# A change to a kernel

A Trainium2 kernel in raw Bass. Each change is traced through the code before it is run; then its result is given, and at the end why.

## The inputs

From the reference program:

~~~python
D_MODEL = 1024
BATCH = 1
SEQ = 512
DEPTH = 2
DEC_BATCH = 8
DEC_SEQ = 1
PAST_LEN = 4096
PAGE_SIZE = 128
N_MIXERS = 2
N_RET_LAYERS = (DEPTH + N_MIXERS - 1) // N_MIXERS
N_GDN_LAYERS = DEPTH // N_MIXERS
RET_HEADS = 4
RET_DK = D_MODEL // RET_HEADS
RET_DV = 2 * RET_DK
RET_IN = 2 * RET_HEADS * RET_DK + 2 * RET_HEADS * RET_DV
RET_CHUNK = 64
ROPE_BASE = 10000.0
GDN_HEADS = 8
GDN_DK = 128
GDN_DV = 128
GDN_QKV = GDN_HEADS * (2 * GDN_DK + GDN_DV)
GDN_IN = GDN_QKV + GDN_HEADS * GDN_DV + 2 * GDN_HEADS
CONV_W = 4
GDN_CHUNK = 64
D_FF = 2816
EPS = 1e-6
kernel_name = 'retention_gdn_macaron_decode_step'
_drawn_inputs = setup_inputs
def setup_inputs(seed: int = 0) -> dict:
    key = jax.random.key(seed)
    ks = jax.random.split(key, 17)
    f32 = jnp.float32
    def nrm(k, shape, scale):
        return jax.random.normal(k, shape, f32) * scale
    x_prompt = nrm(ks[0], (BATCH, SEQ, D_MODEL), 1.0)
    x_sample = nrm(ks[1], (DEC_BATCH, DEC_SEQ, D_MODEL), 1.0)
    state_ret = nrm(ks[2], (N_RET_LAYERS, DEC_BATCH, RET_HEADS, RET_DK, RET_DV), 1.0)
    state_gdn = nrm(ks[3], (N_GDN_LAYERS, DEC_BATCH, GDN_HEADS, GDN_DK, GDN_DV), 0.5)
    state_gdn_conv = nrm(ks[4], (N_GDN_LAYERS, DEC_BATCH, CONV_W - 1, GDN_QKV), 1.0)
    norm_g = 1.0 + nrm(ks[5], (DEPTH, 3, D_MODEL), 0.05)
    ffn_gu = nrm(ks[6], (DEPTH, 2, D_MODEL, 2 * D_FF), D_MODEL ** -0.5)
    ffn_down = nrm(ks[7], (DEPTH, 2, D_FF, D_MODEL), D_FF ** -0.5)
    ret_w_in = nrm(ks[8], (N_RET_LAYERS, D_MODEL, RET_IN), D_MODEL ** -0.5)
    ret_w_out = nrm(ks[9], (N_RET_LAYERS, RET_HEADS * RET_DV, D_MODEL), (RET_HEADS * RET_DV) ** -0.5)
    gdn_w_in = nrm(ks[10], (N_GDN_LAYERS, D_MODEL, GDN_IN), D_MODEL ** -0.5)
    gdn_conv_w = nrm(ks[11], (N_GDN_LAYERS, CONV_W, GDN_QKV), CONV_W ** -0.5)
    gdn_a_log = jnp.log(jax.random.uniform(ks[12], (N_GDN_LAYERS, GDN_HEADS), f32, 1.0, 16.0))
    dt = jnp.exp(jax.random.uniform(ks[13], (N_GDN_LAYERS, GDN_HEADS), f32, math.log(1e-3), math.log(1e-1)))
    gdn_dt_bias = dt + jnp.log(-jnp.expm1(-dt))
    gdn_norm_w = 1.0 + nrm(ks[14], (N_GDN_LAYERS, GDN_DV), 0.05)
    gdn_w_out = nrm(ks[15], (N_GDN_LAYERS, GDN_HEADS * GDN_DV, D_MODEL), (GDN_HEADS * GDN_DV) ** -0.5)
    final_g = 1.0 + nrm(ks[16], (D_MODEL,), 0.05)
    return {'x_prompt': x_prompt, 'x_sample': x_sample, 'state_ret': state_ret, 'state_gdn': state_gdn,
            'state_gdn_conv': state_gdn_conv, 'norm_g': norm_g, 'ffn_gu': ffn_gu, 'ffn_down': ffn_down,
            'ret_w_in': ret_w_in, 'ret_w_out': ret_w_out, 'gdn_w_in': gdn_w_in, 'gdn_conv_w': gdn_conv_w,
            'gdn_a_log': gdn_a_log, 'gdn_dt_bias': gdn_dt_bias, 'gdn_norm_w': gdn_norm_w,
            'gdn_w_out': gdn_w_out, 'final_g': final_g}
def setup_inputs(seed=0):
    import zlib
    import numpy as np
    out = dict(_drawn_inputs(seed))
    spreads = {}
    factors = {'gdn_norm_w': 2.707}
    for name, (base, spread) in spreads.items():
        noise = np.random.default_rng([zlib.crc32(name.encode()), seed]).standard_normal(out[name].shape)
        drawn = base * np.exp(spread * noise) if base else spread * noise
        out[name] = __import__('jax').numpy.asarray(drawn.astype(out[name].dtype))
    for name, factor in factors.items():
        out[name] = (out[name] * factor).astype(out[name].dtype)
    return out
~~~

## The kernel

This version passes the check below. Parts that the changes do not touch are left out, as marked.

~~~python
from contextlib import ExitStack
import concourse.bass as bass
from concourse import mybir
F32 = mybir.dt.float32
F32R = mybir.dt.float32r
ALU = mybir.AluOpType
ACT = mybir.ActivationFunctionType
P = 128
D, SEQ, DEC = 1024, 512, 8
KT = D // P
NTOK = SEQ + DEC
HALF = NTOK // 2
# ... lines 13 to 15 left out
SLOT = 16 * P
RH, RK, RV = 4, 256, 512
RET_SCALE = RK ** -0.5
RING = 4
LOW = 32
# ... lines 21 to 26 left out
    def did(self, name):
        assert self.names[self.seen % len(self.names)] == name, (name, self.names[self.seen % len(self.names)])
        self.seen += 1
        return 1
RET_T = Steps("p0 p1 p23 k01 v0 v1 v2 k23 v3 vs o0 o1 o2 o3 s0 s1 n "
              "b0 b1 b2 b3 q0 q1 b4 b5 q2 q3 b6 b7 q4 q5 q6 q7 ns")
RET_V = Steps("q k pt0 pt1 pt23 k01 k23 vlo ro u0 u1 on0 u2 u3 y0 lo0 on1 u4 u5 y1 lo1 on2 u6 u7 y2 lo2 on3 "
              "os ossq rs osn ys2 yh2 yl2 y3 ys yh lo3 yl")
RET_A = Steps("v0 v1 v2 v3 vs o0 sq0 o1 sq1 o2 sq2 o3 sq3 s0 s1 root "
# ... lines 36 to 39 left out
GH, GG, GC, LV = 8, 4, 4, 6
GDN_SLOTS, GDN_UNITS = 10, 24
GDN_SLOT_DONE = [0, 2, 4, 6, 8, 10, 12, 14, 16, 20, 24]
TAPS = 4
U_LEN = TAPS - 1 + SEQ + TAPS * DEC
C_LEN = U_LEN - (TAPS - 1)
# ... lines 46 to 59 stand in the diff
                        out += [f"os{GC * p + b}" for b in early[l]]
# ... lines 61 to 68 stand in the diff
PRE_T = Steps("cw ba tb bcol blast smp")
PRE_V = Steps("wg cw pk bf ba y m d di z w p0 p1 p2 p3 p4 p5 p6 l r sp a bcol cdl kd beb sma smb eab")
# ... lines 71 to 73 left out
SPREAD_AFTER = {12: [0], 13: [1, 2, 3], 14: [4, 5, 6, 7]}
GDN_T = Steps(" ".join([
# ... lines 76 to 93 stand in the diff
    def __init__(self, kind, slots, units, cols, norm, index):
        self.per_slot, self.per_unit = max(slots, units) // slots, max(slots, units) // units
        self.kind, self.slots, self.units, self.cols, self.norm, self.index = kind, slots, units, cols, norm, index
# ... lines 97 to 100 left out
def plan():
# ... lines 102 to 113 left out
    slot, unit, part = 0, KT, KT
    for n, ph in enumerate(phases):
        ph.slot0, ph.unit0, ph.part0 = slot, unit, part
        slot, unit = slot + ph.slots, unit + ph.units
        part += max(ph.slots, ph.units)
        ph.next_cols = phases[n + 1].cols if n + 1 < len(phases) else 0
# ... lines 120 to 130 left out
def build(nc, a, outs):
    with ExitStack() as ctx:
        def sb(name, shape, dt=F32, stack=ctx):
            return stack.enter_context(nc.sbuf_tensor(name, shape, dt))
# ... lines 135 to 140 left out
        wh = sb("wh", [P, 2, SLOT], F32R)
        wl = sb("wl", [P, 2, SLOT], F32R)
# ... lines 143 to 146 left out
        eps = sb("eps", [P, 1])
        ssq = sb("ssq", [P, NTOK])
        sq = sb("sq", [P, 2, NTOK])
        rinv = sb("rinv", [P, NTOK])
        ps = ctx.enter_context(nc.psum_tensor("ps", [P, 8, 512], F32))
        def pair(u):
            return ps[:, 2 * (u % 2):2 * (u % 2) + 2, 0:HALF]
        def halves(ap):
            return ap.rearrange("p (h t) -> p h t", h=2)
        w_landed = [sem("w_landed0"), sem("w_landed1")]
        w_high = sem("w_high")
        w_low = sem("w_low")
        parts_done = sem("parts_done")
        acc_free = sem("acc_free")
# ... lines 161 to 187 left out
        gdn_t, gdn_v, gdn_a, gdn_p = sem("gdn_t"), sem("gdn_v"), sem("gdn_a"), sem("gdn_p")
# ... lines 189 to 193 left out
        eps_set = sem("eps_set")
        rst_zero = sem("rst_zero")
# ... lines 196 to 206 left out
            return t[:].rearrange("p h n -> p (h n)")
        def gather(n):
# ... lines 209 to 214 stand in the diff
            xin = sb("xin", [P, 4, D], stack=st)
# ... lines 216 to 243 left out
        with ExitStack() as st:
            with ExitStack() as sc:
# ... lines 246 to 249 left out
                norm_w = sb("norm_w", [P, 1], stack=sc)
# ... lines 251 to 254 left out
            with ExitStack() as sc:
                sb("ffn_below", [P, FFN_WORDS], stack=sc)
                wba = sb("wba", [P, KT, 2 * GH], stack=sc)
# ... lines 258 to 263 stand in the diff
            gs = sb("gs", [P, GG, P], stack=st)
# ... lines 265 to 285 left out
            with ExitStack() as sc:
                names = "d1 d2 eb kb kd vb m mt t1 la lb u".split()
# ... lines 288 to 299 stand in the diff
        levels = [gcon[:, (3 + n) * P:(4 + n) * P] for n in range(7)]
# ... lines 301 to 380 left out
        def _(pool):
# ... lines 382 to 449 left out
            def gdn_body(ph, g):
                T, V, A, Q = GDN_T, GDN_V, GDN_A, GDN_P
# ... lines 452 to 462 left out
                pool.wait_ge(gdn_a, A("cse2", g))
# ... lines 464 to 466 left out
                    pool.dma_start(cols(outs[7][0, b]), c_out[4 + 4 * b:7 + 4 * b]).then_inc(c_stored, 16)
# ... lines 468 to 473 stand in the diff
                            pool.wait_ge(c_stored, 144 * (g + 1))
                        add(ch["d1"][:], ch["dd"][:], every(biglo), ALU.add).then_inc(gdn_p, Q.did(f"n1.{c}"))
                    for l in range(1, LV + 1):
                        for c, ch in both:
                            if l < 3:
                                pool.wait_ge(gdn_v, V(f"m0.{c}" if l == 2 else f"L.{c}", g))
                            if l > 2:
                                pool.wait_ge(gdn_t, T(f"t{l - 2}.{c}", g))
                            add(ch["lb" if l % 2 else "la"][:], ch["d1"][:], every(levels[l]), ALU.mult).then_inc(gdn_p, Q.did(f"l{l}.{c}"))
                        if l in (2, 4):
                            for b in range(GC * p + l - 2, GC * p + l):
                                pool.wait_ge(g_landed[b % RING], 32 * g + 16 * p + 16)
                                pool.wait_ge(gdn_t, T(f"r{p}", g))
                                mine = g_ring[:, b % RING]
                                add(mine, mine, heads(eab[:, 0, h0:h0 + GG, b]), ALU.mult).then_inc(gdn_p, Q.did(f"se{b}"))
                    for c, ch in both:
                        pool.wait_ge(gdn_v, V("s0" if c == 0 else f"S.{c - 1}", g))
                        add(gs2[:], gs[:], heads(cdrep[:, c, h0:h0 + GG]), ALU.mult).then_inc(gdn_p, Q.did(f"s2.{c}"))
                    for b in range(GC * p, GC * p + GC):
                        pool.wait_ge(gdn_v, V(f"sn{b}", g))
                        pool.dma_start(state(outs[6], b), g_ring[:, b % RING]).then_inc(g_stored[b % RING], 16)
                    if p == 0:
                        for b in range(RING):
# ... lines 497 to 504 stand in the diff
                if ph.kind == "gdn":
# ... lines 506 to 528 left out
        def _(pe):
# ... lines 530 to 542 left out
            def products(q, s, n_tiles, col0, step, high, low, kt0, first, last_):
                for t in range(n_tiles):
                    c = col0 + t * step
                    hi_w, lo_w = wh[:, s, c:c + P], wl[:, s, c:c + P]
                    begin, end = first and t == 0, last_ and t == n_tiles - 1
                    for w_, v, b_, e_ in ((hi_w, high, begin, False), (hi_w, low, False, False), (lo_w, high, False, end)):
                        for h in range(2):
                            m_ = nc.tensor.matmul(ps[:, 2 * q + h, 0:HALF], w_, v[:, kt0 + t, h * HALF:(h + 1) * HALF],
                                                  start=b_, stop=e_)
                return m_
# ... lines 553 to 740 left out
            def gdn_body(ph, g):
                T, V, A, Q = GDN_T, GDN_V, GDN_A, GDN_P
                h0 = g * GG
                def v(name):
                    pe.wait_ge(gdn_v, V(name, g))
                def act_(name):
                    pe.wait_ge(gdn_a, A(name, g))
                def did(m_, name):
                    m_.then_inc(gdn_t, T.did(name))
# ... lines 750 to 774 left out
                if g == 0:
# ... lines 776 to 782 stand in the diff
                def unit(n):
                    if n % 2 == 0:
                        pe.wait_ge(w_low, ph.slot0 + GDN_SLOTS * g + n // 2 + 1)
                    pe.wait_ge(acc_free, ph.unit0 + GDN_UNITS * g + n - 1)
                    in_products(n % 2, (n // 2) % 2, False, n % 2).then_inc(parts_done, 1)
                for n in range(15):
# ... lines 789 to 794 left out
                    if n in LENGTH_AFTER:
# ... lines 796 to 820 stand in the diff
                                                      gq[:, h, SEQ + b:SEQ + b + 1], start=True, stop=True)
                            did(m_, f"os{b}")
                for p in range(2):
                    both = [(2 * p + x_, 4 - 4 * x_, chain[x_]) for x_ in range(2)]
# ... lines 825 to 827 left out
                    for c, bb, ch in both:
                        at_ = slice(c * P, (c + 1) * P)
                        if p == 0 and c == 1:
                            unit(15)
                            pe.wait_ge(acc_free, ph.unit0 + GDN_UNITS * g + 16)
                        v(f"aut.{c}")
                        did(nc.tensor.matmul(ps[:, bb, :], ones[:], ch["t1"][:].rearrange("p h n -> p (h n)"), start=True, stop=True), f"br.{c}")
                        for n, src, name in ((1, gk, "kt"), (2, gv, "vt")):
                            for h in range(GG):
                                m_ = nc.tensor.transpose(ps[:, bb + n, h * P:(h + 1) * P], src[:, h, at_], ident[:])
                            did(m_, f"{name}.{c}")
# ... lines 839 to 844 stand in the diff
                        for h in range(GG):
                            m_ = nc.tensor.matmul(ps[:, bb + 1, h * P:(h + 1) * P], gk[:, h, at_], gq[:, h, at_], start=True, stop=True)
# ... lines 847 to 856 left out
                    for l in range(1, LV + 1):
                        for c, bb, ch in both:
# ... lines 859 to 861 left out
                            else:
                                v(f"a{l - 1}.{c}")
# ... lines 864 to 869 stand in the diff
                                v(f"dd.{c}")
                                act_(f"eb.{c}")
# ... lines 872 to 876 left out
                            sample_step(p, l, 1 + c % 2)
# ... lines 878 to 883 stand in the diff
                    for c, bb, ch in both:
# ... lines 885 to 890 stand in the diff
                        for h in range(GG):
                            o = ps[:, bb + 1, h * P:(h + 1) * P]
                            nc.tensor.matmul(o, gs[:, h, :], ch["eb"][:, h, :], start=True, stop=False)
# ... lines 894 to 928 stand in the diff
                    gdn_pre(ph)
# ... lines 930 to 980 left out
        def _(act):
            def split(ph, k, s, cols, done=None):
                act.wait_ge(w_landed[s], 16 * (k - s) + 32)
                if not isinstance(k, int) or k >= 2:
                    act.wait_ge(parts_done, ph.slot_done(k - 2) if done is None else done)
                nc.scalar.activation(wh[:, s, 0:cols], raw[:, s, 0:cols], ACT.Copy).then_inc(w_high, 1)
# ... lines 987 to 1069 left out
            def gdn_body(ph, g, last):
                T, V, A, Q = GDN_T, GDN_V, GDN_A, GDN_P
# ... lines 1072 to 1074 left out
                def t_(name):
                    act.wait_ge(gdn_t, T(name, g))
                def v(name):
                    act.wait_ge(gdn_v, V(name, g))
                t_("ct")
                nc.scalar.activation(c_old[:], ps[:, 6, 0:12 * 3 * DEC], ACT.Copy).then_inc(gdn_a, A.did("ctc"))
                for n in range(12):
# ... lines 1082 to 1095 left out
                    if n < 8:
                        if n == 0:
                            act.wait_ge(x_ssq, KT * ph.norm)
                        if n >= 2:
                            t_(f"ln{n - 2}")
                        act.wait_ge(gdn_a, A(f"si{n}", g))
                        nc.scalar.activation(sq[:, n % 2, :], dst[:, n % 4, :], ACT.Square).then_inc(gdn_a, A.did(f"sq{n}"))
                    if n == 9:
                        t_("ln7")
                        act.wait_ge(eps_set, 6)
                        nc.scalar.activation(halves(roots[:]), ps[0:GH, 4:6, 0:HALF], ACT.Sqrt, scale=scale_q[:, 0:1], bias=eps_q[:, 0:1])\
# ... lines 1107 to 1114 stand in the diff
                        v(f"dd.{c}")
                        copy(ch["eb"][:], bb, f"eb.{c}", ACT.Exp)
                        act.wait_ge(gdn_p, Q(f"n1.{c}", g))
                        nc.scalar.activation(ch["d1"][:], ch["d1"][:], ACT.Exp, scale=-1.0).then_inc(gdn_a, A.did(f"d1.{c}"))
                    for c, bb, ch in both:
                        v(f"n2.{c}")
# ... lines 1121 to 1126 stand in the diff
                    for l in range(1, LV + 1):
                        for c, bb, ch in both:
                            if l < LV:
# ... lines 1130 to 1132 left out
                                nc.scalar.activation(dst, none.broadcast_to([P, dst.shape[1], 2 ** l]), ACT.Copy)\
                                    .then_inc(gdn_a, A.did(f"z{l}.{c}"))
                        for c, bb, ch in both:
                            t_(f"t{l}.{c}")
                            nc.scalar.activation(blocks(flat(ch["t1"]), l, 1), blocks(ps[:, bb + 3, :], l, 1), ACT.Copy).then_inc(gdn_a, A.did(f"t{l}.{c}"))
                    for c, bb, ch in both:
                        t_(f"u.{c}")
# ... lines 1140 to 1163 stand in the diff
                    if last:
                        act.wait_ge(acc_free, ph.unit0 + GDN_UNITS * g + 16 + n + 1)
                        scaled(ph.norm, n, n % 2, False)
            for ph in phases:
# ... lines 1168 to 1192 left out
                if ph.kind == "down":
                    def body(i, last):
                        for q in range(2):
# ... lines 1196 to 1203 left out
                            nc.scalar.activation(xh[:, t, :], x[:, t, :], ACT.Copy,
                                                 scale=gains[:, bass.ds(KT * ph.norm + t, 1)]).then_inc(x_high, 1)
# ... lines 1206 to 1215 left out
        def _(dve):
            def split(ph, k, s, cols):
                dve.wait_ge(w_high, k + 1)
                nc.vector.tensor_tensor(wl[:, s, 0:cols], raw[:, s, 0:cols], wh[:, s, 0:cols].bitcast(F32),
                                        ALU.subtract).then_inc(w_low, 1)
# ... lines 1221 to 1238 left out
            def ret_body(ph, h, last):
# ... lines 1240 to 1248 left out
                V, A, T = RET_V, RET_A, RET_T
# ... lines 1250 to 1320 left out
                        nc.vector.tensor_copy(o_s[:].rearrange("p e b -> p (e b)"), ps[:, 7, 0:4 * DEC]).then_inc(ret_v, V.did("os"))
# ... lines 1322 to 1428 left out
            def gdn_body(ph, g, last):
                T, V, A, Q = GDN_T, GDN_V, GDN_A, GDN_P
# ... lines 1431 to 1434 left out
                def t_(name):
                    dve.wait_ge(gdn_t, T(name, g))
                def v(name):
                    dve.wait_ge(gdn_v, V(name, g))
                def act_(name):
                    dve.wait_ge(gdn_a, A(name, g))
                def did(m_, name):
                    m_.then_inc(gdn_v, V.did(name))
# ... lines 1443 to 1449 left out
                for n in range(12):
# ... lines 1451 to 1466 left out
                    w_ = lambda j: conv_w[:, j, (n // 4) * GH + h0 + n % 4:(n // 4) * GH + h0 + n % 4 + 1]
# ... lines 1468 to 1476 left out
                    if n == 10:
# ... lines 1478 to 1484 stand in the diff
                def gate_unit(n):
                    dve.wait_ge(parts_done, ph.part0 + GDN_UNITS * g + 12 + n + 1)
                    nc.vector.tensor_tensor(halves(gz[:, n, :]), pair(n), halves(rinv[:]), ALU.mult).then_inc(acc_free, 1)
                for n in range(3):
# ... lines 1489 to 1491 left out
                    for m in SPREAD_AFTER.get(12 + n, []):
                        t_(f"bc{m}")
                        dst = (gq, gk)[m // 4][:, m % 4, :]
                        b_ = 4 + 2 * (m % 2)
                        did(nc.vector.tensor_tensor(halves(dst), halves(dst), ps[:, b_:b_ + 2, 0:HALF], ALU.mult), f"dq{m}")
                def sample_step(p, l):
                    tt = nc.vector.tensor_tensor
                    first = GC * p
                    if l == 1:
                        t_(f"r{p}")
                        w_, at_ = wt[:, :, first:first + GC], slice(first, first + GC)
                        r_ = ps[:, 1, 0:GG * GC].rearrange("p (h b) -> p h b", h=GG)
                        did(tt(w_, r_, eab[:, 0, h0:h0 + GG, at_], ALU.mult), f"wa{p}")
                        v(f"wa{p}")
                        did(tt(w_, gv[:, :, SEQ + first:SEQ + first + GC], w_, ALU.subtract), f"wb{p}")
                        v(f"wb{p}")
                        did(tt(w_, w_, eab[:, 1, h0:h0 + GG, at_], ALU.mult), f"wc{p}")
                        v(f"wc{p}")
                    if l in (2, 4):
                        for b in range(first + l - 2, first + l):
                            t_(f"wr{b}")
                            did(tt(dg[b % 2], by_head(5 - 4 * (b % 2)), heads(gk[:, :, SEQ + b]), ALU.mult), f"kw{b}")
                            dve.wait_ge(gdn_p, Q(f"se{b}", g))
                            v(f"kw{b}")
                            did(tt(g_ring[:, b % RING], g_ring[:, b % RING], dg[b % 2], ALU.add), f"sn{b}")
                    if l in (3, 5):
                        for b in range(first + l - 3, first + l - 1):
                            t_(f"os{b}")
                            did(nc.vector.tensor_copy(gq[:, :, SEQ + b], ps[:, 5 - 4 * (b % 2), 0:GG]), f"oz{b}")
                    if l in (1, 3):
                        if l == 3:
# ... lines 1523 to 1528 stand in the diff
                    tt = nc.vector.tensor_tensor
                    hs = lambda t, c: heads(t[:, c, h0:h0 + GG])
# ... lines 1531 to 1538 left out
                    for c, bb, ch in both:
# ... lines 1540 to 1545 left out
                        did(tt(ch["kd"][:], by_head(bb + 1), hs(kdcol, c), ALU.mult), f"kd.{c}")
                        t_(f"vt.{c}")
                        did(tt(ch["vb"][:], by_head(bb + 2), heads(small[:, 6, c, h0:h0 + GG]), ALU.mult), f"vb.{c}")
                        v(f"dd.{c}")
                        did(tt(ch["d2"][:], ch["dd"][:], every(negup), ALU.add), f"n2.{c}")
                    for c, bb, ch in both:
                        t_(f"kk.{c}")
                        act_(f"d1.{c}")
                        for h in range(GG):
                            m_ = nc.vector.scalar_tensor_tensor(ch["d1"][:, h, :], by_head(bb + 3)[:, h, :], small[:, 6, c, h0 + h:h0 + h + 1],
# ... lines 1556 to 1561 left out
                    for c, bb, ch in both:
# ... lines 1563 to 1565 left out
                        act_(f"eb.{c}")
                        did(tt(ch["eb"][:], gq[:, :, c * P:(c + 1) * P], ch["eb"][:], ALU.mult), f"qd.{c}")
# ... lines 1568 to 1573 stand in the diff
                            v(f"m0.{c}" if l == 1 else f"b{l - 1}.{c}")
                            mine = blocks(flat(ch["mt"]), l, 1)
                            did(tt(mine, mine, blocks(ps[:, bb, :], l, 1), ALU.subtract), f"a{l}.{c}")
                            if l < LV:
                                t_(f"b{l}.{c}")
# ... lines 1579 to 1613 stand in the diff
                        scaled_low(ph.norm, n)
# ... lines 1615 to 1736 left out
~~~

## The check

Each version is built for the chip and then run in the instruction-level simulator with its race detector on. The run must end, and the outputs must be finite and agree with the reference within bounds. A version can fail by a data race, a semaphore race, a deadlock, NaN or inf, wrong values, a read of memory that it has not written, or a refusal by the build. The simulator fills memory that was never written with NaN and refuses most reads of bytes that still belong to an earlier tile. The race detector takes semaphore waits and drains, with what follows from them, as order. Queue order serves between TensorE's matmuls and transposes, except in the row-tile case below; on another engine it does not order a compute instruction's write after an earlier compute instruction's read, whatever the distance. It also counts as data races, when nothing orders them, two engines on one PSUM bank and 32-partition quadrant, reads included; two matmuls from different row tiles of one tiling mode into one bank and quadrant; and two Pool instructions in which different Q7 cores both read or both write the same 16 partitions, the cores being counted from each operand's start partition. A wait on an engine's compute instruction covers its earlier compute instructions. Most reads of SBUF or PSUM bytes last written under another tensor's name are refused, padding included.

## Change 1, to the kernel above

~~~diff
--- before.py
+++ after.py
@@ -46,14 +46,20 @@
 TAIL = U_LEN - SEQ
 FFN_WORDS = (2 + 2 * FT) * NTOK
 GDN_WORDS = 24560
-def pairs(before, level, late, samples=None, early={}):
+def pairs(before, level, late, samples=None, early={}, norm={}):
     out = []
     for p in range(2):
         both = (2 * p, 2 * p + 1)
-        for group in before:
-            out += [f"{n}.{c}" for c in both for n in group.split()]
+        extra = lambda at_: norm.get(at_, "").split() if p else []
+        out += extra("start")
+        for i, group in enumerate(before):
+            for c in both:
+                out += [f"{n}.{c}" for n in group.split()]
+                out += extra(f"before{i}.{c}")
         for l in range(1, LV + 1):
             for group in level:
+                if group == "a b" and l == LV:
+                    out += extra("last level")
                 for c in both:
                     out += [f"{n}{l}.{c}" for n in group.split() if not (l == LV and n in ("b", "z"))]
                     if group == "a b" and l in early and c % 2 == 0:
@@ -61,8 +67,11 @@
             if samples and l in samples:
                 out += [f"{n}{p}" for n in samples[l][0].split()]
                 out += [f"{n}{GC * p + b}" for b in samples[l][1] for n in samples[l][2].split()]
+            out += extra(f"level{l}")
         for group in late:
-            out += [f"{n}.{c}" for c in both for n in group.split()]
+            for c in both:
+                for n in group.split():
+                    out += [f"{n}.{c}"] + extra(f"{n}.{c}")
     return " ".join(out)
 def each(n, *names):
     return " ".join(f"{m}{i}" for i in range(n) for m in names)
@@ -76,18 +85,22 @@
     "ct", " ".join((f"cs{TURN_AFTER[n]} " if n in TURN_AFTER else "") + (f"ln{LENGTH_AFTER[n]} " if n in LENGTH_AFTER else "")
                    + " ".join(f"bc{m}" for m in SPREAD_AFTER.get(n, [])) for n in range(16)),
     pairs(["br kt vt kk", "qk mt"], ["t", "a b"], ["u wk", "w o s"],
-          early={3: (0,), 5: (2,)}, samples={1: ("r", (), ""), 2: ("", (0, 1), "wr"), 3: ("", (1,), "os"), 4: ("", (2, 3), "wr"), 5: ("", (3,), "os")}),
-    each(4, "nn"), each(4, "nb")]))
+          early={3: (0,), 5: (2,)}, samples={1: ("r", (), ""), 2: ("", (0, 1), "wr"), 3: ("", (1,), "os"), 4: ("", (2, 3), "wr"), 5: ("", (3,), "os")},
+          norm={"before0.2": each(4, "nnA"), "last level": each(4, "nbA"), "w.2": "hu0", "s.2": "hu1", "w.3": "hu2"}),
+    "hu3 hu4", each(4, "nnB"), "hu5 hu6 hu7", each(4, "nbB")]))
 GDN_V = Steps(" ".join([
     "uz s0", each(11, "ux", "ca", "cb", "cc", "cd"), "ri rh rl ux11 ca11 cb11 cc11 cd11", each(8, "dq"),
     pairs(["aut", "dd kb kd vb n2", "L l0 m0", "pt qd"], ["a b"], ["W S"],
           {1: ("wa wb wc", (0, 1), "dg"), 2: ("", (0, 1), "kw sn"), 3: ("", (0, 1, 2, 3), "oz"), 4: ("", (2, 3), "kw sn"),
-           5: ("", (2, 3), "oz")}).replace("oz2 oz3", "dg2 dg3", 1).replace("oz6 oz7", "dg6 dg7", 1),
-    "rn rnh rnl y0 yz0 y1 yz1 lo0 y2 yz2 lo1 y3 yz3 lo2 lo3"]))
+           5: ("", (2, 3), "oz")},
+          norm={"level4": "rnA", "level5": "rhA rlA", "last level": "yA0 yA1", "level6": "yzA0 yzA1 loA0 loA1",
+                "S.2": "xa0", "W.3": "xa1", "S.3": "xa2"}).replace("oz2 oz3", "dg2 dg3", 1).replace("oz6 oz7", "dg6 dg7", 1),
+    "xa3 xa4 rnB rhB rlB xa5 xa6 yB0 yzB0 yB1 yzB1 xa7 loB0 yB2 yzB2 loB1 yB3 yzB3 loB2 loB3"]))
 GDN_A = Steps(" ".join([
     "ctc", each(4, "si", "sq"), "si4 cse0 sq4 si5 sq5 si6 sq6 si7 sq7 si8 cse1 si9 rt si10 si11 cse2",
-    pairs(["eb d1", "d2", "mt"], ["z", "t"], ["u wk", "oc"]),
-    "sz", each(4, "nsq"), "nrt", each(4, "hi")]))
+    pairs(["eb d1", "d2", "mt"], ["z", "t"], ["u wk", "oc"],
+          norm={"start": each(4, "sqA"), "before1.3": "sz rtA", "wk.2": "hiA0 hiA1"}),
+    each(4, "sqB"), "rtB", each(4, "hiB")]))
 GDN_P = Steps(" ".join([
     pairs(["n1"], ["l"], ["s2"], {2: ("", (0, 1), "se"), 4: ("", (2, 3), "se")})]))
 class Phase:
@@ -209,6 +222,8 @@
             return one_col[:, GH - 1 - n:2 * GH - 1 - n]
         def spread(n):
             return gpick[:, n:n + 1].broadcast_to([LOW + GH, P])
+        def by_two(bank):
+            return ps[:, bank, :].rearrange("p (h n) -> p h n", h=2)
         def by_head(bank, n=P):
             return ps[:, bank, 0:GG * n].rearrange("p (h n) -> p h n", h=GG)
         with ExitStack() as st:
@@ -258,6 +273,9 @@
                 conv_rows = sb("conv_rows", [TAPS * 3 * GH, P], stack=sc)
                 gpick_in = sb("gpick_in", [LOW + GH, GH], stack=sc)
             gq = sb("gq", [P, GG, NTOK], stack=st)
+            with ExitStack() as sc:
+                gyh = sb("gyh", [P, GG, NTOK], F32R, stack=sc)
+                gyl = sb("gyl", [P, GG, NTOK], F32R, stack=sc)
             gk = sb("gk", [P, GG, NTOK], stack=st)
             gv = sb("gv", [P, GG, NTOK], stack=st)
             gz = sb("gz", [P, GG, NTOK], stack=st)
@@ -288,12 +306,8 @@
                 chain = [{n: sb(f"{n}_{x_}", [P, GG, P], stack=sc) for n in names} for x_ in range(2)]
                 for ch in chain:
                     ch["dd"], ch["wk"] = ch["u"], ch["lb"]
-            with ExitStack() as sc:
-                gyh = sb("gyh", [P, GG, NTOK], F32R, stack=sc)
-                gyl = sb("gyl", [P, GG, NTOK], F32R, stack=sc)
-                gsq = sb("gsq", [P, 4, NTOK], stack=sc)
-                roots_o = sb("roots_o", [GH, NTOK], stack=sc)
-                rst_o = sb("rst_o", [LOW + GH, NTOK], F32R, stack=sc)
+        gsq, roots_o, rst_o = gk, gv[0:GH, 0, :], gyl[0:LOW + GH, 1, :]
+        part = {"A": slice(0, 2 * P), "B": slice(2 * P, NTOK)}
         wt = ssq[:, 0:GG * DEC].rearrange("p (h b) -> p h b", h=GG)
         dg = [sq[:, n, 0:GG * P].rearrange("p (h n) -> p h n", h=GG) for n in range(2)]
         ut, negup, biglo = (gcon[:, n * P:(n + 1) * P] for n in range(3))
@@ -468,6 +482,9 @@
                 add = lambda o, i0, i1, op: nc.gpsimd.tensor_tensor(o, i0, i1, op)
                 for p in range(2):
                     both = [(2 * p + x_, chain[x_]) for x_ in range(2)]
+                    if p:
+                        pool.wait_ge(gdn_t, T("vt.1", g))
+                        nc.gpsimd.memset(rst_o[:, part["A"]].bitcast(F32), 0.0).then_inc(rst_zero, 1)
                     for c, ch in both:
                         pool.wait_ge(gdn_v, V(f"dd.{c}", g))
                         if p == 0:
@@ -497,8 +514,8 @@
                             pool.wait_ge(g_stored[b], 32 * g + 16)
                             pool.wait_ge(gdn_t, T(f"os{b}", g))
                             pool.dma_start(g_ring[:, b], state(a["state_gdn"], b + RING)).then_inc(g_landed[b], 16)
+                nc.gpsimd.memset(rst_o[:, part["B"]].bitcast(F32), 0.0).then_inc(rst_zero, 1)
                 pool.wait_ge(gdn_v, V("S.3", g))
-                nc.gpsimd.memset(rst_o[:].bitcast(F32), 0.0).then_inc(rst_zero, 1)
                 pool.dma_start(outs[3][0, 0, h0:h0 + GG].rearrange("h p e -> p h e"), gs[:]).then_inc(gs_stored, 16)
             sum_squares(0)
             for ph in phases:
@@ -776,7 +793,7 @@
                     pe.wait_ge(ssq_root, ph.norm)
                 pe.wait_ge(c_landed, 16 * (g + 1))
                 if g:
-                    pe.wait_ge(gdn_v, GDN_V("yz3", g - 1))
+                    pe.wait_ge(gdn_v, GDN_V("yzB3", g - 1))
                 for n in range(12):
                     m_ = nc.tensor.transpose(ps[:, 6, n * 24:(n + 1) * 24], c_in[:, n // 4, (n % 4) * P:(n % 4 + 1) * P], ident[0:24, 0:24])
                 did(m_, "ct")
@@ -796,25 +813,42 @@
                         lengths(LENGTH_AFTER[n])
                     for m in SPREAD_AFTER.get(n, []):
                         spread_out(m)
+                def out_part(n, name, t):
+                    w_ = slice((n % 4) * P + t * 4 * P, (n % 4 + 1) * P + t * 4 * P)
+                    hi_w, lo_w, at_ = wh[:, n // 4, w_], wl[:, n // 4, w_], part[name]
+                    o = ps[:, 7 - 4 * (n % 2), 0:at_.stop - at_.start]
+                    nc.tensor.matmul(o, hi_w, gyh[:, t, at_], start=t == 0, stop=False)
+                    nc.tensor.matmul(o, hi_w, gyl[:, t, at_], start=False, stop=False)
+                    return nc.tensor.matmul(o, lo_w, gyh[:, t, at_], start=False, stop=t == GG - 1)
+                def first_half(n):
+                    if n % 4 == 0:
+                        pe.wait_ge(w_low, ph.slot0 + GDN_SLOTS * g + 8 + n // 4 + 1)
+                    if n == 0:
+                        v("loA1")
+                    if n >= 2:
+                        v(f"xa{n - 2}")
+                    for t in range(GG):
+                        m_ = out_part(n, "A", t)
+                    did(m_, f"hu{n}")
                 v("dq7")
                 act_("si11")
-                def sample_step(p, l, part):
+                def sample_step(p, l, step):
                     if l == 1:
-                        if part == 0:
+                        if step == 0:
                             v("pt.1" if p == 0 else "pt.3")
-                        for b in (GC * p + part,) if part < 2 else (GC * p + 2, GC * p + 3):
+                        for b in (GC * p + step,) if step < 2 else (GC * p + 2, GC * p + 3):
                             pe.wait_ge(g_landed[b % RING], 32 * g + 16 * p + 16)
                             for h in range(GG):
                                 m_ = nc.tensor.matmul(ps[:, 1, h * GC + b % GC:h * GC + b % GC + 1], g_ring[:, b % RING, h, :],
                                                       gk[:, h, SEQ + b:SEQ + b + 1], start=True, stop=True)
-                        if part == 2:
+                        if step == 2:
                             did(m_, f"r{p}")
-                    if l in (2, 4) and part == 2:
+                    if l in (2, 4) and step == 2:
                         for b in range(GC * p + l - 2, GC * p + l):
                             v(f"dg{b}")
                             did(nc.tensor.matmul(ps[:, 5 - 4 * (b % 2), :], ones[:], sq[:, b % 2, 0:GG * P], start=True, stop=True), f"wr{b}")
-                    if l in (3, 5) and part:
-                        for b in (GC * p + l - 4 + part,):
+                    if l in (3, 5) and step:
+                        for b in (GC * p + l - 4 + step,):
                             v(f"sn{b}")
                             for h in range(GG):
                                 m_ = nc.tensor.matmul(ps[:, 5 - 4 * (b % 2), h:h + 1], g_ring[:, b % RING, h, :],
@@ -839,6 +873,11 @@
                         for h in range(GG):
                             m_ = nc.tensor.matmul(ps[:, bb + 3, h * P:(h + 1) * P], gk[:, h, at_], gk[:, h, at_], start=True, stop=True)
                         did(m_, f"kk.{c}")
+                        if c == 2:
+                            for h in range(GG):
+                                act_(f"sqA{h}")
+                                did(nc.tensor.matmul(ps[0:GH, 3, part["A"]], gather(h), gsq[:, h, part["A"]], start=h == 0, stop=h == GG - 1),
+                                    f"nnA{h}")
                     for c, bb, ch in both:
                         at_ = slice(c * P, (c + 1) * P)
                         v(f"kd.{c}")
@@ -864,6 +903,12 @@
                                 act_(f"t{l - 1}.{c}")
                             four(bb + 3, ch["lb" if l % 2 else "la"], ch["mt"], f"t{l}.{c}")
                         sample_step(p, l, 0)
+                        if p and l == LV:
+                            v("oz7")
+                            v("rlA")
+                            for h in range(GG):
+                                did(nc.tensor.matmul(ps[:, 5 - 4 * (h // 2), (h % 2) * 2 * P:(h % 2 + 1) * 2 * P], spread(h), rst_o[:, part["A"]],
+                                                     start=True, stop=True), f"nbA{h}")
                         for c, bb, ch in both:
                             act_(f"t{l}.{c}")
                             if l == 1:
@@ -878,6 +923,8 @@
                     for c, bb, ch in both:
                         v(f"a{LV}.{c}")
                         v(f"oz{GC * p + GC - 1}")
+                        if p:
+                            v(f"yA{c - 2}")
                         four(bb + 1, ch["mt"], ch["vb"], f"u.{c}")
                         act_(f"t{LV}.{c}")
                         four(bb + 3, ch["kb"], ch["mt"], f"wk.{c}")
@@ -885,6 +932,8 @@
                         act_(f"wk.{c}")
                         v("s0" if c == 0 else f"S.{c - 1}")
                         four(bb, ch["wk"], gs, f"w.{c}")
+                        if p:
+                            first_half(2 * (c - 2))
                         act_(f"u.{c}")
                         v(f"W.{c}")
                         v(f"qd.{c}")
@@ -894,35 +943,36 @@
                             m_ = nc.tensor.matmul(o, ch["u"][:, h, :], ch["d2"][:, h, :], start=False, stop=True)
                         did(m_, f"o.{c}")
                         four(bb + 2, ch["kd"], ch["u"], f"s.{c}")
+                        if c == 2:
+                            act_("wk.3")
+                            first_half(1)
+                first_half(3)
+                first_half(4)
                 for h in range(GG):
-                    act_(f"nsq{h}")
-                    for q in range(2):
-                        m_ = nc.tensor.matmul(ps[0:GH, 2 + q, 0:HALF], gather(h), gsq[:, h, q * HALF:(q + 1) * HALF],
-                                              start=h == 0, stop=h == GG - 1)
-                    did(m_, f"nn{h}")
-                v("rnl")
+                    act_(f"sqB{h}")
+                    if h == 0:
+                        v("W.2")
+                    did(nc.tensor.matmul(ps[0:GH, 4, 0:NTOK - 2 * P], gather(h), gsq[:, h, part["B"]], start=h == 0, stop=h == GG - 1), f"nnB{h}")
+                for n in (5, 6, 7):
+                    first_half(n)
+                v("rlB")
+                v("W.3")
+                v("S.2")
                 for h in range(GG):
-                    if h >= 2:
-                        v(f"y{h - 2}")
-                    for q in range(2):
-                        m_ = nc.tensor.matmul(ps[:, 4 + 2 * (h % 2) + q, 0:HALF], spread(h), rst_o[:, q * HALF:(q + 1) * HALF],
-                                              start=True, stop=True)
-                    did(m_, f"nb{h}")
-                slot0, unit0 = ph.slot0 + GDN_SLOTS * g + 8, ph.unit0 + GDN_UNITS * g + 16
-                pe.wait_ge(w_low, slot0 + 1)
+                    did(nc.tensor.matmul(ps[:, (5, 6, 0, 1)[h], 0:NTOK - 2 * P], spread(h), rst_o[:, part["B"]], start=True, stop=True), f"nbB{h}")
                 for t in range(GG):
-                    v(f"lo{t}")
+                    v(f"loB{t}")
                     for n in range(2):
                         if t == 0:
-                            pe.wait_ge(acc_free, unit0 + n - 1)
-                        m_ = products(n, 0, 1, n * P + t * 4 * P, 4 * P, gyh, gyl, t, t == 0, t == GG - 1)
+                            v(f"xa{6 + n}")
+                        m_ = out_part(n, "B", t)
                         if t == GG - 1:
                             m_.then_inc(parts_done, 1)
                 for n in range(2, KT):
-                    if n == 4:
-                        pe.wait_ge(w_low, slot0 + 2)
-                    pe.wait_ge(acc_free, unit0 + n - 1)
-                    products(n % 2, n // 4, 4, (n % 4) * P, 4 * P, gyh, gyl, 0, True, True).then_inc(parts_done, 1)
+                    pe.wait_ge(acc_free, ph.unit0 + GDN_UNITS * g + 16 + n - 1)
+                    for t in range(GG):
+                        m_ = out_part(n, "B", t)
+                    m_.then_inc(parts_done, 1)
             for ph in phases:
                 if ph.kind == "gdn":
                     first_units(ph, False)
@@ -1107,8 +1157,20 @@
                             .then_inc(gdn_a, A.did("rt"))
                 split_next(6)
                 split_next(7)
+                def square(h, name):
+                    nc.scalar.activation(gsq[:, h, part[name]], gq[:, h, part[name]], ACT.Square).then_inc(gdn_a, A.did(f"sq{name}{h}"))
+                def root(name, bank):
+                    at_ = part[name]
+                    t_(f"nn{name}3")
+                    nc.scalar.activation(roots_o[:, at_], ps[0:GH, bank, 0:at_.stop - at_.start], ACT.Sqrt, scale=1.0 / P, bias=eps[0:GH, 0:1])\
+                        .then_inc(gdn_a, A.did(f"rt{name}"))
                 for p in range(2):
                     both = [(2 * p + x_, 4 - 4 * x_, chain[x_]) for x_ in range(2)]
+                    if p:
+                        act.wait_ge(gdn_a, A("oc.1", g))
+                        t_("vt.1")
+                        for h in range(GG):
+                            square(h, "A")
                     def copy(dst, bank, name, f_=ACT.Copy):
                         nc.scalar.activation(dst, by_head(bank), f_).then_inc(gdn_a, A.did(name))
                     for c, bb, ch in both:
@@ -1121,6 +1183,10 @@
                         nc.scalar.activation(ch["d2"][:], ch["d2"][:], ACT.Exp).then_inc(gdn_a, A.did(f"d2.{c}"))
                     if p == 0:
                         split_next(8)
+                    else:
+                        act.wait_ge(acc_free, ph.unit0 + GDN_UNITS * g + 16)
+                        nc.scalar.activation(gz[:], gz[:], ACT.Silu).then_inc(gdn_a, A.did("sz"))
+                        root("A", 3)
                     for c, bb, ch in both:
                         t_(f"mt.{c}")
                         copy(ch["mt"][:], bb + 2, f"mt.{c}")
@@ -1140,24 +1206,23 @@
                         copy(ch["u"][:], bb + 1, f"u.{c}")
                         t_(f"wk.{c}")
                         copy(ch["wk"][:], bb + 3, f"wk.{c}")
+                        if c == 2:
+                            for n in range(2):
+                                v(f"yzA{n}")
+                                both_ = slice(2 * n, 2 * n + 2)
+                                nc.scalar.activation(gyh[:, both_, part["A"]], gq[:, both_, part["A"]], ACT.Copy).then_inc(gdn_a, A.did(f"hiA{n}"))
                     for c, bb, ch in both:
                         t_(f"o.{c}")
                         nc.scalar.activation(gq[:, :, c * P:(c + 1) * P], by_head(bb + 1), ACT.Copy).then_inc(gdn_a, A.did(f"oc.{c}"))
-                act.wait_ge(acc_free, ph.unit0 + GDN_UNITS * g + 16)
-                nc.scalar.activation(gz[:], gz[:], ACT.Silu).then_inc(gdn_a, A.did("sz"))
-                v("S.3")
                 v("oz7")
-                t_("s.3")
                 for h in range(GG):
                     if h == 0:
                         act.wait_ge(gdn_a, A("oc.3", g))
-                    nc.scalar.activation(gsq[:, h, :], gq[:, h, :], ACT.Square).then_inc(gdn_a, A.did(f"nsq{h}"))
-                t_("nn3")
-                nc.scalar.activation(halves(roots_o[:]), ps[0:GH, 2:4, 0:HALF], ACT.Sqrt, scale=1.0 / P, bias=eps[0:GH, 0:1])\
-                    .then_inc(gdn_a, A.did("nrt"))
+                    square(h, "B")
+                root("B", 4)
                 for h in range(GG):
-                    v(f"yz{h}")
-                    nc.scalar.activation(gyh[:, h, :], gq[:, h, :], ACT.Copy).then_inc(gdn_a, A.did(f"hi{h}"))
+                    v(f"yzB{h}")
+                    nc.scalar.activation(gyh[:, h, part["B"]], gq[:, h, part["B"]], ACT.Copy).then_inc(gdn_a, A.did(f"hiB{h}"))
                 for n in range(KT):
                     if n == 3:
                         split_next(9)
@@ -1478,7 +1543,7 @@
                         act_("rt")
                         did(nc.vector.reciprocal(roots[:], roots[:]), "ri")
                         v("ri")
-                        dve.wait_ge(rst_zero, 2 * g + 1)
+                        dve.wait_ge(rst_zero, 3 * g + 1)
                         did(nc.vector.tensor_copy(rst[0:GH, :], roots[:]), "rh")
                         v("rh")
                         did(nc.vector.tensor_tensor(rst[LOW:LOW + GH, :], roots[:], rst[0:GH, :].bitcast(F32), ALU.subtract), "rl")
@@ -1523,6 +1588,20 @@
                             v(f"sn{first + 1}")
                         for b in range(first + l - 1, first + l + 1):
                             did(tt(dg[b % 2], every(ident[:]), heads(wt[:, :, b]), ALU.mult), f"dg{b}")
+                def inverse(name):
+                    act_(f"rt{name}")
+                    did(nc.vector.reciprocal(roots_o[:, part[name]], roots_o[:, part[name]]), f"rn{name}")
+                def inverse_split(name):
+                    hi_, lo_ = rst_o[0:GH, part[name]], rst_o[LOW:LOW + GH, part[name]]
+                    v(f"rn{name}")
+                    dve.wait_ge(rst_zero, 3 * g + (2 if name == "A" else 3))
+                    did(nc.vector.tensor_copy(hi_, roots_o[:, part[name]]), f"rh{name}")
+                    v(f"rh{name}")
+                    did(nc.vector.tensor_tensor(lo_, roots_o[:, part[name]], hi_.bitcast(F32), ALU.subtract), f"rl{name}")
+                def out_add(n):
+                    t_(f"hu{n}")
+                    xt = x[:, n, part["A"]]
+                    did(nc.vector.tensor_tensor(xt, ps[:, 7 - 4 * (n % 2), 0:2 * P], xt, ALU.add), f"xa{n}")
                 v("dq7")
                 for p in range(2):
                     both = [(2 * p + x_, 4 - 4 * x_, chain[x_]) for x_ in range(2)]
@@ -1568,6 +1647,11 @@
                     if p == 0:
                         split_next(8)
                     for l in range(1, LV + 1):
+                        if p and l == LV:
+                            for n in range(2):
+                                mine = gq[:, 2 * n:2 * n + 2, part["A"]]
+                                t_(f"nbA{2 * n + 1}")
+                                did(nc.vector.scalar_tensor_tensor(mine, mine, norm_w[:, 0:1], by_two(5 - 4 * n), ALU.mult, ALU.mult), f"yA{n}")
                         for c, bb, ch in both:
                             t_(f"a{l}.{c}")
                             act_(f"mt.{c}" if l == 1 else f"t{l}.{c}")
@@ -1579,35 +1663,56 @@
                                 mine = blocks(flat(ch["m"]), l, 0)
                                 did(tt(mine, mine, blocks(ps[:, bb + 2, :], l, 0), ALU.subtract), f"b{l}.{c}")
                         sample_step(p, l)
+                        if p and l == 4:
+                            inverse("A")
+                        if p and l == 5:
+                            inverse_split("A")
+                        if p and l == LV:
+                            act_("sz")
+                            for n in range(2):
+                                mine = gq[:, 2 * n:2 * n + 2, part["A"]]
+                                v(f"yA{n}")
+                                did(tt(mine, mine, gz[:, 2 * n:2 * n + 2, part["A"]], ALU.mult), f"yzA{n}")
+                            for n in range(2):
+                                both_ = slice(2 * n, 2 * n + 2)
+                                act_(f"hiA{n}")
+                                t_("nbA3")
+                                did(tt(gyl[:, both_, part["A"]], gq[:, both_, part["A"]], gyh[:, both_, part["A"]].bitcast(F32), ALU.subtract), f"loA{n}")
                     for c, bb, ch in both:
                         t_(f"w.{c}")
                         act_(f"u.{c}")
                         did(tt(ch["u"][:], ch["u"][:], by_head(bb), ALU.subtract), f"W.{c}")
+                        if c == 3:
+                            out_add(1)
                         t_(f"s.{c}")
                         dve.wait_ge(gdn_p, Q(f"s2.{c}", g))
                         did(tt(gs[:], gs2[:], by_head(bb + 2), ALU.add), f"S.{c}")
-                act_("nrt")
-                did(nc.vector.reciprocal(roots_o[:], roots_o[:]), "rn")
-                v("rn")
-                dve.wait_ge(rst_zero, 2 * g + 2)
-                did(nc.vector.tensor_copy(rst_o[0:GH, :], roots_o[:]), "rnh")
-                v("rnh")
-                did(nc.vector.tensor_tensor(rst_o[LOW:LOW + GH, :], roots_o[:], rst_o[0:GH, :].bitcast(F32), ALU.subtract), "rnl")
-                act_("sz")
+                        if p:
+                            out_add(2 * (c - 2))
+                out_add(3)
+                out_add(4)
+                inverse("B")
+                inverse_split("B")
+                out_add(5)
+                out_add(6)
                 for h in range(GG):
-                    t_(f"nb{h}")
-                    b_ = 4 + 2 * (h % 2)
-                    mine = halves(gq[:, h, :])
-                    did(nc.vector.scalar_tensor_tensor(mine, mine, norm_w[:, 0:1], ps[:, b_:b_ + 2, 0:HALF], ALU.mult, ALU.mult), f"y{h}")
-                    v(f"y{h}")
-                    did(nc.vector.tensor_tensor(gq[:, h, :], gq[:, h, :], gz[:, h, :], ALU.mult), f"yz{h}")
+                    t_(f"nbB{h}")
+                    mine = gq[:, h, part["B"]]
+                    did(nc.vector.scalar_tensor_tensor(mine, mine, norm_w[:, 0:1], ps[:, (5, 6, 0, 1)[h], 0:NTOK - 2 * P], ALU.mult, ALU.mult), f"yB{h}")
+                    v(f"yB{h}")
+                    did(nc.vector.tensor_tensor(mine, mine, gz[:, h, part["B"]], ALU.mult), f"yzB{h}")
+                    if h == 1:
+                        out_add(7)
                     for low in ((), (0,), (1,), (2, 3))[h]:
-                        act_(f"hi{low}")
-                        did(nc.vector.tensor_tensor(gyl[:, low, :], gq[:, low, :], gyh[:, low, :].bitcast(F32), ALU.subtract), f"lo{low}")
+                        act_(f"hiB{low}")
+                        if low == 0:
+                            t_("nbB3")
+                        did(nc.vector.tensor_tensor(gyl[:, low, part["B"]], gq[:, low, part["B"]], gyh[:, low, part["B"]].bitcast(F32), ALU.subtract),
+                            f"loB{low}")
                 for n in range(KT):
                     dve.wait_ge(parts_done, ph.part0 + GDN_UNITS * g + 16 + n + 1)
-                    xt = halves(x[:, n, :])
-                    nc.vector.tensor_tensor(xt, pair(n), xt, ALU.add).then_inc(acc_free, 1)
+                    xt = x[:, n, part["B"]]
+                    nc.vector.tensor_tensor(xt, ps[:, 7 - 4 * (n % 2), 0:NTOK - 2 * P], xt, ALU.add).then_inc(acc_free, 1)
                     if n == 3:
                         split_next(9)
                     if last:
~~~

### Trace

1. Hunks, in order.
- `pairs` gains `norm`, adding names for p=1 only.
- `GDN_T`, `GDN_V` and `GDN_A` gain A/B names.
- `by_two` views one bank as two halves.
- `gyh` and `gyl` are allocated and released after `gq`, so they lie under `gk` and `gv`. The old block over the chain is gone. `gsq`=`gk`, `roots_o`=`gv[0:4,0]`, `rst_o`=`gyl[0:36,1]`. A is columns 0:256 and B is 256:520.
- Pool: memset of `rst_o` A at p=1, and of B at the end.
- PE: `ct` waits on yzB3. `out_part` and `first_half` use banks 7 and 3. `nnA` uses bank 3 and `nbA` banks 5 and 1. `nnB` uses bank 4, `nbB` banks 5, 6, 0, 1. Outputs are B only.
- ACT: sqA, sz, rtA (bank 3), hiA, then the B half.
- DVE: `rst_zero` counts 3g+1, +2, +3. New are rnA, rhA, rlA, yA, yzA, loA, `out_add`, and the B versions.

2. Name order against code. ACT at p=1: sqA0..3 ("start"), eb.2 d1.2 eb.3 d1.3, d2.2 d2.3, then sz rtA ("before1.3"). The code squares, loops eb/d1, loops d2, then does Silu and `root("A", 3)`. Equal. PE: br.2 kt.2 vt.2 kk.2 nnA0..3, br.3 kt.3 vt.3 kk.3. The code's `if c == 2` gives the same. Late part: w.2 hu0 o.2 s.2 hu1 w.3 hu2 o.3 s.3 hu3 hu4. Equal. The DVE tail, "xa3 xa4 rnB rhB rlB xa5 xa6 yB0 yzB0 yB1 yzB1 xa7 loB0 ...", matches its h loop. No assert fires.

3. Overlays. `gk`, `gyh`, `gv` and `gyl` are each 4*520*4 = 8320 bytes per partition, so the pairs coincide. Does sqA overwrite live `gk` columns 0:256? ACT first waits for oc.1, which follows o.1 on PE, after kt, kk and qk of chunks 0 and 1. Closed. The `rst_o` A memset lands on `gv` head 1, columns 0:256, whose chunk readers are vt.0 and vt.1; `pool.wait_ge(gdn_t, T("vt.1", g))` covers them. hiA writes `gyh` over `gsq` A, and ACT has already waited for nnA3. loA writes over `rst_o` and `roots_o` after `t_("nbA3")`, itself behind `v("rlA")`. All ordered.

4. B memset on Pool: does it wait for vt.3 and wb1? Before it, `s2.3` waits for S.2, which waits for s.2, a PE instruction later than vt.3; sn7 follows wb1. Closed. `rst_zero` rises by three per g, all from Pool, in the order rst, A, B; the rst memset itself is in left-out lines.

5. Bank 3, the place chosen for nnA. p=1 gives `both` = (2, bb 4), (3, bb 0). At c=2 PE issues kk.2 into bank 7, then `nc.tensor.matmul(ps[0:GH, 3, part["A"]], gather(h), ...)`, four accumulating matmuls into partitions 0:4, columns 0:256 of bank 3. The loop goes on to c=3: `v("aut.3")`, br.3 into bank 0, kt.3 bank 1, vt.3 bank 2, then kk.3: `nc.tensor.matmul(ps[:, bb + 3, h * P:(h + 1) * P], gk..., start=True, stop=True)` with bb+3 = 3, h=0..3, so all 512 columns on all 128 partitions. Has ACT read the sums by then?

6. The reader is `root("A", 3)`: `t_("nnA3")`, then an activation over `ps[0:GH, 3, 0:256]`. It stands after d1.3 and d2.3. d2.3 needs `v("n2.3")`, and on DVE n2.3 comes after `t_("vt.3")` for vb.3. So rtA cannot run before vt.3 has finished. Between vt.3 and kk.3 PE has no wait at all: the printed transpose loop ends with `did(m_, f"{name}.{c}")` and the hunk's first context line is the kk loop. Hidden lines 825 to 827 stand before the c loop, and a wait for rtA anywhere before vt.3 would be a cycle. Thus nothing orders rtA's read before kk.3's write. The reverse order is missing too: rtA waits only for nnA3, which precedes kk.3, and its earlier waits reach vt.3, not kk.3. That is unordered access to the same PSUM bytes from two engines.

7. Consequences. The Trainium skill's PSUM page says a TensorE write and a ScalarE read in one bank and quadrant at once is a collision with no arbitration. In practice kk.3 follows vt.3 at once while rtA waits for vb.3, n2.3, the d2 exponentials and a Silu over `gz`, so the root reads k·k products instead of sums of squares. Some could be negative, giving NaN later, but the missing order is the detector's to report. DVE's L.3 read of bank 3 waits for kk.3 and d1.3 only, so it is unordered with rtA as well.

8. Other banks, briefly. hu0 in bank 7 follows `act_("wk.2")`. hu1 in bank 3 follows `act_("wk.3")`. hu2 waits for xa0, hu3 for xa1. nbA in banks 5 and 1 waits for oz7, and u.2/u.3, which reuse those banks, wait for yA0/yA1. nnB in bank 4 waits for W.2. nbB waits for S.2 (bank 6), W.3 (bank 0) and, through rlB after rtB, the earlier copies. Output n=0,1 wait for xa6, xa7; later ones use `acc_free`. These close.

9. Weight slots. first_half(4) waits for `w_low` at slot 9. Is that split made early enough, given `split_next(9)` sits at n==3 of the final loop? `split_next` itself is left out. Its name, `next_cols`, and the count of 20 parts at n==3 (slot 8 finished) fit `split_next(k)` making slot k+1, so slot 9 comes from `split_next(8)` at p=0. On that reading there is no hang; the definition is unseen.

10. Weighing. The deadlock doubt rests on an unseen helper and the evidence leans against it. The bank 3 fault stands on printed lines and holds on every schedule: kk.3 overwrites the nnA sums with no order against rtA. Wrong values or NaN would follow from the same fault, but the race comes first. The forecast is a data race between kk.3's write and rtA's read of PSUM bank 3.

Verdict before the run: it fails with a data race (chance of passing: 4 in 100).

### Result

The version failed with a data race.

~~~text
PsumBankConflict: PSUM bank conflict (core 0): Activation READ(ps) and the earlier PE WRITE(ps) both use PSUM bank 3, partitions 0-31, and nothing orders them: the earlier instruction is PE instruction #14316 and engine Activation is only synchronized with PE instructions through #14312.
Prior Instruction I-8385 :  PE Matmult out=[dt.float32@ps_set+1920:[[4096, 128], [1, 128]]] in=[dt.float32@gk_set+1944:[[2080, 128], [1, 128]], dt.float32@gk_set+1944:[[2080, 128], [1, 128]]] start_tensor_calc=True stop_tensor_calc=True tile_size=(128, 128) tile_position=(0, 0)  update:S[gdn_t]++1
Current Instruction I-13374 : ACT Activation wait:S[gdn_t]>=102 out=[dt.float32@gv_set:[[2080, 8], [1, 256]]] in=[dt.float32@ps_set+1536:[[4096, 8], [1, 256]], dt.float32@eps_set:[[1, 8], [1, 1]], 0.0078125, 0] func=ActivationFunctionType.Sqrt  update:S[gdn_a]++1
~~~

## Trying a fix

Steps 5 and 6 found it: I-8385, PE #14316, writing `ps_set+1920`, is the last `kk.3` matmul; I-13374 is `rtA` reading `ps_set+1536`. Synchronization ends at #14312, the end of `vt.3`. PE must wait for `rtA` before `kk.3`; no bank lies idle to hold the sums instead.

~~~diff
--- before.py
+++ after.py
@@ -871,4 +871,6 @@
                                 m_ = nc.tensor.transpose(ps[:, bb + n, h * P:(h + 1) * P], src[:, h, at_], ident[:])
                             did(m_, f"{name}.{c}")
+                        if c == 3:
+                            act_("rtA")
                         for h in range(GG):
                             m_ = nc.tensor.matmul(ps[:, bb + 3, h * P:(h + 1) * P], gk[:, h, at_], gk[:, h, at_], start=True, stop=True)
~~~

The wait puts all four `kk.3` writes, and thus the read for `L.3`, after `rtA`. The printed waits make no cycle: `rtA` needs `nnA3`, the gates and `d2.3`, whose chain ends at `vt.3`, and all of that precedes `kk.3` on PE. No count or space changes. What remains is a second fault hidden behind the first, in the overlays, the tail banks or the unseen `split_next`; the printed waits there appear complete. Chance of passing: 80 in 100.

The patched version passed the check.

The pass confirms that `act_("rtA")` before `kk.3` orders the pair without a deadlock; the patched version was not run on a chip. It cures the fault. `kk.3` gives up its overlap with the `d2` exponentials, the Silu and the root. "no bank lies idle" is too strong: after `dd.2` and `eb.2` have read `br.2`, bank 4 likely stands free until level 1, though `nnA` would have to move there.

## Why change 1 failed

The rule is in the message and, in the Trainium skill, on the PSUM page: two engines on one bank and quadrant must be ordered, reads included. The original kernel took its norm sums in banks 2 and 3 after the chunk work, with no `kk` following in that group, so no root shared a bank with a pending chunk product. By that page a chip can be harmed too, by a collision or by overwritten sums. This is not run.

The trace in hindsight. The forecast was right, and steps 5 and 6 decided it with the pair the message names. Step 1 is false where it says "`roots_o`=`gv[0:4,0]`" and "`rst_o`=`gyl[0:36,1]`": GH is 8 and LOW is 32, so they are 0:8 and 0:40. Step 5 repeats this with "into partitions 0:4". Neither changes the finding. Step 9 rested on the left-out `split_next` and leaned to no hang; the patched version passes with those calls unchanged, which settles that doubt. Step 6's cycle argument against a hidden wait holds. Step 7's second pair, `L.3` against the root in bank 3, was real by the printed waits though not reported; in the patched version `L.3` waits for `kk.3`, which now waits for the root.

To carry over. When a result is parked in a PSUM bank that other work also uses, check that the reader waits for the producer, and that every access to that bank and quadrant by another engine, reads included, is ordered with the reader. A later matmul that overwrites the parked result must come after the reader.
